# A change to a kernel

A Trainium2 kernel in raw Bass. Each change is traced through the code before it is run; then its result is given, and at the end why.

## The inputs

From the reference program:

~~~python
D_MODEL = 1024
BATCH = 1
SEQ = 512
DEPTH = 1
SSM_HEADDIM = 64
SSM_HEADS = 16
SSM_INNER = SSM_HEADS * SSM_HEADDIM
SSM_GROUPS = 2
SSM_HPG = SSM_HEADS // SSM_GROUPS
SSM_STATE = 64
CONV_K = 4
CHUNK = 128
CONV_DIM = SSM_INNER + 2 * SSM_GROUPS * SSM_STATE
ATT_HEADS = 8
ATT_HEADDIM = 128
ATT_INNER = ATT_HEADS * ATT_HEADDIM
Q_BLOCK = 128
N_BRANCHES = 2
EPS = 1e-6
IN_SPLITS = (SSM_INNER, CONV_DIM, SSM_HEADS, ATT_INNER, ATT_INNER, ATT_INNER, ATT_INNER, ATT_HEADS, N_BRANCHES * D_MODEL)
IN_COLS = int(sum(IN_SPLITS))
DEPTH_2 = 2
N_A = DEPTH_2 // 2
N_B = DEPTH_2 - N_A
N_HEADS = 16
HEAD_DIM = D_MODEL // N_HEADS
CONV_W = 31
FFN_DIM = 2816
FFN_CONV_W = 3
PLE_DIM = 256
LN_EPS = 1e-5
DN_ALPHA = (2.0 * DEPTH_2) ** 0.25
DN_BETA = (8.0 * DEPTH_2) ** -0.25
_drawn_inputs = setup_inputs
def setup_inputs(seed=0):
    out = dict(first_inputs(seed))
    for name, value in second_inputs(seed + 1).items():
        if name != "x":
            out[name + "_2"] = value
    return out
def setup_inputs(seed=0):
    import zlib
    import numpy as np
    out = dict(_drawn_inputs(seed))
    spreads = {}
    factors = {'b_ada': 8.0,
     'norm_w': 4.372,
     'conv_b': 25.32,
     'd_skip': 200.0,
     'ssm_norm_w': 6.897,
     'b_gate': 29.973,
     'a_pw1_b_2': 8.0,
     'a_dw_b_2': 6.556,
     'a_ln_g_2': 75.281,
     'a_ln_b_2': 70.806,
     'a_pw2_b_2': 24.338,
     'ffn_conv_b_2': 8.0}
    for name, (base, spread) in spreads.items():
        noise = np.random.default_rng([zlib.crc32(name.encode()), seed]).standard_normal(out[name].shape)
        drawn = base * np.exp(spread * noise) if base else spread * noise
        out[name] = __import__('jax').numpy.asarray(drawn.astype(out[name].dtype))
    for name, factor in factors.items():
        out[name] = (out[name] * factor).astype(out[name].dtype)
    return out
~~~

## The kernel

This version passes the check below. Parts that the changes do not touch are left out, as marked.

~~~python
from contextlib import ExitStack
import numpy as np
import concourse.bass as bass
from concourse import mybir
F32 = mybir.dt.float32
F32R = mybir.dt.float32r
BF16 = mybir.dt.bfloat16
ACT = mybir.ActivationFunctionType
ALU = mybir.AluOpType
AX_X = mybir.AxisListType.X
P = 128
D = 1024
T = 512
KC = D // P
NT = T // P
# ... lines 16 to 22 left out
SB_HEADS, SB_DIM = 16, 64
# ... lines 24 to 49 left out
V_GROUPS, V_S = 2, 2
V_BANKS = (4, 0)
STAGES = [("xbc", XBC_C // 2), ("q", 4), ("z", 4), ("k", 4), ("ssm_out", 8), ("v", 4), ("za", 4), ("att_out", 8),
          ("w_out", 4), ("pw1", 8), ("pw2", 4), ("gate0", 4), ("up0", FC), ("down0", 4 * DOWN_S),
          ("q1", 4), ("k1", 4), ("v1", 4), ("wo", 4), ("gate1", 4), ("up1", FC), ("down1", 4 * DOWN_S)]
SLOT0, GROUP0 = {}, {}
_g = _b = 0
for _name, _n in STAGES:
    SLOT0[_name], GROUP0[_name] = _g, _b
    _g += _n
    _b += _n // DOWN_S + 1 if _name.startswith("down") else V_GROUPS if _name in ("v", "v1") else _n
NSLOTS = _g
COUNT = dict(STAGES)
# ... lines 63 to 71 left out
class Step:
    def __init__(self, first, turn=0):
        self.first, self.turn = first, turn
    def val(self, mul=1, add=0):
        return mul * self.first + add + 2 * mul * self.turn
    def half(self, mul=1, add=0):
        return (mul * self.first + add) // 2 + mul * self.turn
    def odd(self, mul=1, add=0):
        return (mul * self.first + add) % 2
class Chain:
    def __init__(self, eng, sem):
        self.eng, self.sem, self.base, self.k = eng, sem, 0, 0
    def did(self, ins):
        ins.then_inc(self.sem, 1)
        self.k += 1
    def settle(self, but=0):
        self.eng.wait_ge(self.sem, self.base + self.k - but)
def steps(eng, chain, n, per, body, head=0, tail=0):
    tail += (n - head - tail) % 2
# ... lines 91 to 96 left out
    for i in range(head):
        one(Step(i))
    turns = (n - head - tail) // 2
    if turns > 0:
        with eng.Fori(0, turns) as t:
            for i in range(2):
                one(Step(head + i, t))
# ... lines 104 to 107 left out
def build(nc, w, w_ada, w_gate, c_row, w_small, w_ple, p_t, x_t, par, out):
    with ExitStack() as ctx:
        KB = 1024
        base = (nc.sbuf_base + 31) // 32 * 32
        def at(name, kb, shape, dt=F32):
            return nc.alloc_sbuf_tensor_at(name, shape, dt, offset=base + int(kb * KB))
        def sem(name):
            return ctx.enter_context(nc.semaphore(name))
# ... lines 116 to 121 left out
        A = 96
# ... lines 123 to 161 left out
        ML = at("ML", A + 20, [P, KC, T], F32R)
        SBC = sum(T - P * k for k in range(NT))
        KS = at("KS", A + 0, [P, SB_HEADS, T], F32R)
        QHH = at("QHH", A + 32, [P, SB_HEADS, T], F32R)
        QL = at("QL", A + 64, [P, KC, T], F32R)
        VTOK = at("VTOK", A + 80, [P, NT, D])
        SYH = at("SYH", A + 0, [P, KC, T], F32R)
        SYL = at("SYL", A + 64, [P, KC, T], F32R)
# ... lines 170 to 175 stand in the diff
        CV = at("CV", A + 20, [P, KC, T])
        DG = at("DG", A + 36, [P, 2, QUADS + 1, P])
        HS = at("HS", A + 44, [P, 2, 4, HSW])
        M0S = at("M0S", 192, [P, T])
        ACCV = at("ACCV", A + 84, [P, 2, 2, HT])
        SQV = at("SQV", A + 88, [P, 2, T])
        FH = at("FH", A + 0, [P, FC, T], F32R)
# ... lines 183 to 222 left out
        PS = ctx.enter_context(nc.psum_tensor("PS", [P, 8, T], F32))
# ... lines 224 to 242 left out
        w_hi, w_lo = sem("w_hi"), sem("w_lo")
        slot_done = sem("slot_done")
        tok_done = sem("tok_done")
        bank_free = sem("bank_free")
# ... lines 247 to 268 left out
        hs_in = [sem("hs_in0"), sem("hs_in1")]
        i32_ready, dg_ready, cp_ps, cv_ready, cv_sum = (sem(s) for s in (
            "i32_ready", "dg_ready", "cp_ps", "cv_ready", "cv_sum"))
        sele_ready = sem("sele_ready")
        cst_ready, csp_ps, csx_hi, csx_lo = sem("cst_ready"), sem("csp_ps"), sem("csx_hi"), sem("csx_lo")
        ple_in, ple_hi, ple_lo, pg_ready, pg_used = (sem(s) for s in (
            "ple_in", "ple_hi", "ple_lo", "pg_ready", "pg_used"))
        gc_ready, sl_ready, ff_hi, ff_lo = (sem(s) for s in ("gc_ready", "sl_ready", "ff_hi", "ff_lo"))
# ... lines 277 to 282 stand in the diff
        s01_ready, m0_ps, d_ready, lsq_ready, lsq_used = (sem(s) for s in (
            "s01_ready", "m0_ps", "d_ready", "lsq_ready", "lsq_used"))
        half_done, st_acc, lst_ps, shift_sq, var_ready, lstd_ready = (sem(s) for s in (
            "half_done", "st_acc", "lst_ps", "shift_sq", "var_ready", "lstd_ready"))
        first_cen = sem("first_cen")
        cm_ps, cm_copy, cv_moved, cv_sq, cv_sq_sum = (sem(s) for s in (
            "cm_ps", "cm_copy", "cv_moved", "cv_sq", "cv_sq_sum"))
        cm_done, mr_ready, pool_lt = sem("cm_done"), sem("mr_ready"), sem("pool_lt")
# ... lines 291 to 293 left out
        LN_AFTER = {"w_out": 0, "conv": 1, "pw2": 2, "down0": 3, "wo": 4, "down1": 5}
        SHIFT_OF = {"conv": 0, "pw2": 1, "down0": 2, "wo": 3, "down1": 4}
        SQ_OF = {"w_out": 0, "pw2": 1, "down0": 2, "wo": 3, "down1": 4}
        S01_OF = {"pw2": 0, "down0": 1, "wo": 2, "down1": 3}
        D0 = {"w_out": 0, "pw2": 2, "down0": 5, "wo": 8, "down1": 11}
# ... lines 299 to 302 left out
        def pair(t, p, cc=slice(0, T)):
            return t[:, 2 * p:2 * p + 2, cc]
        def per_group(stage):
            return DOWN_S if stage.startswith("down") else 1
        def last_bank(stage):
            return 2 * ((GROUP0[stage] + COUNT[stage] // per_group(stage) - (per_group(stage) == 1)) % 2)
        SIG0, _n = {}, 0
        for s in ("ssm_out", "att_out", "pw1", "gate0", "gate1"):
            SIG0[s] = _n
            _n += COUNT[s]
        K_PART = [range(0), range(0, 4), range(4, 8), range(0)]
        GATE_LAG = 3
        FIRST_LO = True
# ... lines 316 to 321 stand in the diff
        def _(pool):
            own = Chain(pool, pool_own)
            own.did(nc.gpsimd.memset(IDENT[:], 0.0))
            own.did(nc.gpsimd.memset(IDB[:], 0.0))
            own.did(nc.gpsimd.memset(M_FOX[:], 0.0))
            own.did(nc.gpsimd.memset(M_SB[:], 0.0))
            own.did(nc.gpsimd.memset(M_SSM[:], 0.0))
            own.did(nc.gpsimd.memset(TRI[:], -1.0))
# ... lines 330 to 354 left out
            def weight_lo(g):
                pool.wait_ge(w_hi, g + 1)
                pool.wait_ge(w_lo, g)
                nc.gpsimd.tensor_tensor(WL[:, g % 2], RAW[:, g % 2], WH[:, g % 2].bitcast(F32),
                                        ALU.subtract).then_inc(w_lo, 1)
# ... lines 360 to 414 left out
            for stage in ("pw2", "down0", "wo"):
# ... lines 416 to 425 left out
        def _(sp):
            sp.dma_start(PAR[:], par).then_inc(par_in, 16)
            for p in (0, 2):
                sp.dma_start(pair(X, p), pair(x_t, p)).then_inc(x_in[p], 16)
            sp.dma_start(RAW[:, 0], w[0]).then_inc(raw_in[0], 16)
            for m in range(1, KC, 2):
                sp.dma_start(ADA[m][:], w_ada[m]).then_inc(ada_in[m], 16)
            sp.dma_start(SWR[:], w_small).then_inc(sw_in, 16)
            for g in (2, 3):
                sp.wait_ge(w_lo, g - 1)
                sp.dma_start(RAW[:, g % 2], w[g]).then_inc(raw_in[g % 2], 16)
            sp.wait_ge(ada_ready, KC // 2)
            sp.dma_start(GA[:], w_gate).then_inc(gate_in, 16)
            def load(g):
                sp.wait_ge(w_lo, g - 1)
                sp.dma_start(RAW[:, g % 2], w[g]).then_inc(raw_in[g % 2], 16)
            def loads(g0, g1):
                with sp.Fori(0, (g1 - g0) // 2) as t:
                    for i in range(2):
                        sp.wait_ge(w_lo, 2 * t + (g0 + i - 1))
                        sp.dma_start(RAW[:, (g0 + i) % 2], w[2 * t + (g0 + i)]).then_inc(raw_in[(g0 + i) % 2], 16)
                if (g1 - g0) % 2:
                    load(g1 - 1)
            def stack(m):
                sp.wait_ge(bank_free, GROUP0["pw1"] + m + 1)
                if m >= 2:
                    sp.wait_ge(cp_ps, m - 1)
                for g in range(4):
                    rows_g = HC[32 * g:32 * g + 32, m, 0:HSW]
                    shifted = bass.AP(rows_g.tensor, rows_g.offset, [list(rows_g.ap[0]), [1, TAPS], [1, HSW]])
                    sp.dma_start(HS[:, m % 2, g, :], shifted).then_inc(hs_in[m % 2], 16)
            loads(4, SLOT0["pw1"] + 2)
            for m in range(KC):
                load(SLOT0["pw1"] + 2 + m)
                stack(m)
            loads(SLOT0["pw2"] + 2, NSLOTS)
            for n, (h, p) in enumerate(((0, 0), (0, 1), (0, 2), (1, 0), (0, 3), (1, 1), (1, 2), (1, 3))):
                sp.wait_ge(out_ready, 2 * (n + 1))
                sp.dma_start(pair(out, p, cols(h)), pair(X, p, cols(h))).then_inc(out_done, 16)
            sp.wait_ge(out_done, 16 * KC)
        @block.tensor
        def _(pe):
            own = None
            def product(ps, wh, wl, xh, xl, start, stop, skip=False):
                nc.tensor.matmul(ps, wh, xh, start=start, stop=False, skip_group_check=skip)
                nc.tensor.matmul(ps, wh, xl, start=False, stop=False, skip_group_check=skip)
                return nc.tensor.matmul(ps, wl, xh, start=False, stop=stop, skip_group_check=skip)
            def slot(s, stage, units, ready=None, last=True, mul=1, part=0, ks=KC, midway=None):
# ... lines 474 to 476 left out
                pe.wait_ge(w_lo, s.val(mul, g0 + 1))
                if part == 0 and not (isinstance(s.val(), int) and s.val(1, GROUP0[stage]) < 2):
                    pe.wait_ge(bank_free, s.val(1, GROUP0[stage] - 1))
                for k in range(ks):
                    if ready:
                        pe.wait_ge(ready[0], ready[1](k))
# ... lines 483 to 488 left out
                mm.then_inc(slot_done, 1)
            def gemm(stage, units, ready=None):
                def one(s):
                    first = isinstance(s.val(), int) and s.val() == 0
                    slot(s, stage, units, ready if first else None)
                steps(pe, None, COUNT[stage], 0, one, head=2 if stage == "xbc" else 1 if ready else 0)
            def slot_step(i, stage, units):
                j, k = divmod(i, KC)
                p, b = (SLOT0[stage] + j) % 2, (GROUP0[stage] + j) % 2
                if k == 0:
                    pe.wait_ge(w_lo, SLOT0[stage] + j + 1)
                    pe.wait_ge(bank_free, GROUP0[stage] + j - (0 if stage == "za" and j == 0 else 1))
                for u, (xh, xl) in enumerate(units):
                    n = u * KC + k
                    mm = product(PS[:, 2 * b + u, :], WH[:, p, n, :], WL[:, p, n, :], xh[:, k, :], xl[:, k, :], k == 0,
                                 k == KC - 1)
                if k == KC - 1:
                    mm.then_inc(slot_done, 1)
# ... lines 507 to 517 stand in the diff
                    for c in range(NT):
                        cc = slice(c * P, (c + 1) * P)
                        ps = PS[:, V_BANKS[g] + c, :]
                        for kk in range(kp):
                            k = kp * part + kk
                            wh, wl = WH[:, p, NT * kk:NT * kk + NT, :], WL[:, p, NT * kk:NT * kk + NT, :]
                            nc.tensor.matmul(ps, H[:, k, cc], wh, start=k == 0, stop=False)
                            nc.tensor.matmul(ps, H[:, k, cc], wl, start=False, stop=False)
                            mm = nc.tensor.matmul(ps, L[:, k, cc], wh, start=False, stop=k == KC - 1)
                        if part == V_S - 1 and c < NT - 1:
                            mm.then_inc(tok_done, 1)
                    mm.then_inc(slot_done, 1)
# ... lines 530 to 546 left out
            def last_slot(stage, units, ready=None):
                per = per_group(stage)
                j = COUNT[stage] - 1
# ... lines 550 to 552 left out
                group = GROUP0[stage] + COUNT[stage] // per - (per == 1)
                pe.wait_ge(w_lo, g + 1)
                pe.wait_ge(bank_free, group - 1)
                for h in range(2):
# ... lines 557 to 564 left out
                    mm.then_inc(half_done if h == 0 else slot_done, 1)
            def first_slot(stage, after, units, stats_midway):
                g, b = SLOT0[stage], GROUP0[stage] % 2
                pe.wait_ge(w_lo, g + 1)
                pe.wait_ge(bank_free, GROUP0[stage] - 1)
# ... lines 570 to 579 left out
                mm.then_inc(slot_done, 1)
            def mixed(stage, units, ready=None, after=None):
                for j in range(COUNT[stage] - 1):
# ... lines 583 to 585 left out
                    slot(Step(j), stage, units, ready if j == 0 else None,
# ... lines 587 to 597 left out
            for k in range(KC):
                pe.wait_ge(h_ready, k + 1)
                for j in range(2):
                    if k == 0:
                        pe.wait_ge(w_lo, j + 1)
# ... lines 603 to 606 left out
                    if k == KC - 1:
                        mm.then_inc(slot_done, 1)
# ... lines 609 to 644 left out
            def b_tokens():
                pe.wait_ge(xc_ready, COUNT["xbc"])
# ... lines 647 to 649 left out
            def cb():
                pe.wait_ge(bt_ready, 1)
                for c in range(NT):
                    cc = slice(c * P, (c + 1) * P)
                    for g in range(SSM_GROUPS):
                        r = slice(g * SSM_N, (g + 1) * SSM_N)
                        mm = nc.tensor.matmul(PS[:, 4 + g, cc], XC[r, KC, cc], XC[r, KC + 1, cc], start=True, stop=True)
# ... lines 657 to 675 left out
            pe.wait_ge(xc_ready, COUNT["xbc"] - 1)
# ... lines 677 to 720 left out
            def y(i):
# ... lines 722 to 728 left out
                for c in range(NT):
                    cc = slice(c * P, (c + 1) * P)
                    for u in range(2):
                        h = 2 * i + u
                        mm = nc.tensor.matmul(PS[u * 64:u * 64 + 64, 4 + i % 2, cc], XD[:, c, h * 64:h * 64 + 64],
                                              MT[:, h % 4, cc], start=c == 0, stop=True, skip_group_check=True)
                    for u in range(2 if c else 0):
                        mm = nc.tensor.matmul(PS[u * 64:u * 64 + 64, 4 + i % 2, cc],
                                              ST[g * 64:g * 64 + 64, c - 1, (r + u) * 64:(r + u) * 64 + 64],
                                              CE[g * 64:g * 64 + 64, r + u, cc], start=False, stop=True,
# ... lines 739 to 749 left out
            for j in range(COUNT["k"]):
# ... lines 751 to 754 left out
            token_major("v")
            def logits(i):
                h, qb = divmod(i, NT)
                n = (qb + 1) * P
                if i < 2:
                    pe.wait_ge(bank_free, GROUP0["v"] + 1)
# ... lines 761 to 832 left out
            mixed("pw2", (ylh, ylh), after="conv")
            def feed_forward(layer, mix):
                gate = f"gate{layer}"
                def ple(j):
                    if j == 1:
                        pe.wait_ge(bank_free, GROUP0[gate])
# ... lines 839 to 853 left out
                for j in range(1, COUNT[gate]):
# ... lines 855 to 859 left out
                for j in range(COUNT[down] // DOWN_S):
                    for part in range(DOWN_S):
                        pe.wait_ge(ff_lo, FC * layer + min(KC * (part + 1), FC))
                        if j == 3 and part == DOWN_S - 1:
                            last_slot(down, ((FH, FL), (FH, FL)))
                        else:
                            slot(Step(j), down, ((FH, FL), (FH, FL)), mul=DOWN_S, part=part, ks=min(KC, FC - part * KC),
                                 last=part == DOWN_S - 1 - (j == 3),
                                 midway=(lambda: ln_shift(down)) if j == 1 and part == 0 else None)
            feed_forward(0, "pw2")
            first_slot("q1", "down0", (hl, hl), True)
# ... lines 871 to 885 stand in the diff
                    nc.tensor.matmul(reg[kc], KS[:, h, kc * P:(kc + 1) * P], QHH[:, h, kc * P:T], start=kc != 3,
                                     stop=True, skip_group_check=True)
                for kc in order:
                    nc.tensor.matmul(reg[kc], KS[r, h, kc * P:(kc + 1) * P], QL[r, c, kc * P:T], start=False,
                                     stop=True, skip_group_check=True)
                for kc in order:
# ... lines 892 to 902 stand in the diff
                            pe.wait_ge(ready, 2 * h + 2)
                        for jc in range(kc, NT):
                            o = SB_OFF[kc] + (jc - kc) * P
                            w = T - jc * P
                            lhs = TRIR[:, 0:P] if kc == jc else TRIR[:, P:P + 1].to_broadcast([P, P])
                            mm = nc.tensor.matmul(flat[:, o:o + w], lhs, ex[:, SB_OFF[jc]:SB_OFF[jc] + w],
                                                  start=False, stop=True, skip_group_check=True)
                mm.then_inc(tri_done, 1)
            def sb_values(h, kcs):
                if kcs[0] == 0:
                    pe.wait_ge(a_ready, h + 2)
                    if h >= 2:
                        pe.wait_ge(so_lo, h)
                for kc in kcs:
                    for u in range(2):
                        mm = nc.tensor.matmul(PS[u * 64:u * 64 + 64, 4 * u + 3, kc * P:T],
                                              VTOK[:, kc, (h + u) * 64:(h + u) * 64 + 64],
                                              AW[AW_OF[h + u]][:, SB_OFF[kc]:SB_OFF[kc] + T - kc * P], start=kc == 0,
                                              stop=True, skip_group_check=True)
# ... lines 922 to 928 stand in the diff
                if i >= 3 and i % 2:
                    sb_values(i - 3, (0,))
                if i >= 4 and i % 2 == 0:
                    sb_values(i - 4, (1, 2, 3))
            sb_values(SB_HEADS - 2, (1, 2, 3))
            mixed("wo", ((SYH, SYL), (SYH, SYL)), (so_lo, lambda k: max(2 * k + 2, SB_HEADS - 1)))
            feed_forward(1, "wo")
            ln_stats("down1", 1)
        @block.scalar
        def _(act):
            own = Chain(act, act_own)
            a = nc.scalar.activation
            tables = nc.scalar.preload_act_table_set
            def split_hi(s, mul, g):
                if isinstance(s.val(), int) and s.val(mul, g) >= NSLOTS:
                    return
                p = s.odd(mul, g)
                act.wait_ge(raw_in[p], 16 * s.half(mul, g) + 16)
                if not (isinstance(s.val(), int) and s.val(mul, g) < 2):
                    act.wait_ge(slot_done, s.val(mul, g - 1))
                a(WH[:, p], RAW[:, p], ACT.Copy).then_inc(w_hi, 1)
            def slots(stage, body, per=0, tail=0, head=0, split_first=True):
                g0 = SLOT0[stage]
                def one(s):
                    if split_first or not (isinstance(s.val(), int) and s.val() == 0):
                        split_hi(s, 1, g0 + 1)
                    body(s, s.odd(1, GROUP0[stage]))
                steps(act, own, COUNT[stage], per, one, tail=tail, head=head)
            def evacuated(s, stage):
                act.wait_ge(slot_done, s.val(1, SLOT0[stage] + 1))
            def squares(src, ready):
                tables("sqrt_and_others")
                for p in range(NP):
                    ready(p)
# ... lines 963 to 967 left out
                a(TT[:, 3, :], NB, ACT.Sqrt, bias=EPS_RMS).then_inc(std_ready, 1)
            def norm_hi(n, dst, hi, bias=None, func=ACT.Identity, ms=range(KC)):
                for m in ms:
                    act.wait_ge(t_ready, KC * n + m + 1)
                    if bias is None:
                        a(hi[:, m, :], dst[:, m, :], ACT.Copy).then_inc(hi_ready, 1)
                    else:
                        a(hi[:, m, :], dst[:, m, :], func, bias=bias(m))
                        a(dst[:, m, :], dst[:, m, :], func, bias=bias(m)).then_inc(hi_ready, 1)
# ... lines 977 to 983 left out
            tables("silu_and_others")
# ... lines 985 to 989 left out
            tables("natural_log_exp_and_others")
# ... lines 991 to 994 left out
            own.did(a(TT[:, 3, :], NB, ACT.Ln, bias=EPS_RMS))
            own.settle()
            a(RSTD, TT[:, 3, :], ACT.Exp, scale=-0.5).then_inc(rstd_ready, 1)
            split_hi(Step(0), 1, 0)
            split_hi(Step(0), 1, 1)
            for m in range(KC):
# ... lines 1001 to 1005 left out
                a(H[:, m, :], XN[:, m, :], ACT.Identity, bias=ADAV[:, m:m + 1], scale=GX[:, m:m + 1])
                a(XN[:, m, :], XN[:, m, :], ACT.Identity, bias=ADAV[:, m:m + 1],
                  scale=GX[:, m:m + 1]).then_inc(hi_ready, 1)
            tables("silu_and_others")
            split_hi(Step(0), 1, 2)
            split_hi(Step(0), 1, 3)
# ... lines 1012 to 1017 left out
            def xbc(j):
                act.wait_ge(bank_free, GROUP0["xbc"] + j + 1)
# ... lines 1020 to 1023 left out
            tables("natural_log_exp_and_others")
            a(AEXP[:], col("a_log", 0, SSM_HEADS), ACT.Exp).then_inc(aexp_ready, 1)
            split_hi(Step(0), 1, 4)
            gate_sums(range(0, 6))
            act.wait_ge(dt_u, 2)
            a(ET[:], ET[:], ACT.Exp).then_inc(dt_e, 1)
            act.wait_ge(dt_w, 1)
            a(LN1[:], W1[:], ACT.Ln).then_inc(dt_l, 1)
            gate_sums(range(6, KC))
            split_hi(Step(0), 1, 5)
            act.wait_ge(dt_x, 1)
            a(DDT[:], DDT[:], ACT.Exp).then_inc(dt_d, 1)
            tables("silu_and_others")
            xbc(2)
            split_hi(Step(0), 1, 6)
# ... lines 1039 to 1042 left out
            tables("exp_and_others")
            act.wait_ge(bt_ps, 1)
            a(BTOK[:].rearrange("p c n -> p (c n)"), PS[:, 4, :], ACT.Copy).then_inc(bt_ready, 1)
            split_hi(Step(0), 1, 7)
# ... lines 1047 to 1049 left out
            for r in range(HPG):
                act.wait_ge(e_ps, r + 1)
                a(EL[:, r, :], PS[:, 6 + r % 2, P - 1::P], ACT.Exp)
                a(CE[:, r, :], PS[:, 6 + r % 2, :], ACT.Exp).then_inc(e_exp, 1)
            def copy(stage, dst, m0, scale):
                def body(s, p):
                    evacuated(s, stage)
                    act.wait_ge(bank_free, s.val(1, GROUP0[stage]))
                    a(rows(dst, s.val(2, m0), 2), PS[:, 2 * p:2 * p + 2, :], ACT.Copy,
                      scale=scale).then_inc(bank_free, 1)
# ... lines 1060 to 1064 left out
            for h in range(SSM_HEADS):
                if h % KC == 1:
                    split_hi(Step(2 + h // KC), 1, SLOT0["q"] + 1)
# ... lines 1068 to 1070 left out
                a(MT[:, h % 4, :], MT[:, h % 4, :], ACT.Exp).then_inc(seg_exp, 1)
            def z(s, p):
                evacuated(s, "z")
                act.wait_ge(bank_free, s.val(1, GROUP0["z"]))
                a(rows(ZS, s.val(2), 2), PS[:, 2 * p:2 * p + 2, :], ACT.Silu).then_inc(bank_free, 1)
            tables("silu_and_others")
            q_copy(Step(3), (GROUP0["q"] + 3) % 2)
            act.wait_ge(y_ps, KC)
            slots("z", z)
            def gates(stage, bias0, name):
                def body(s, p):
                    evacuated(s, stage)
# ... lines 1083 to 1101 stand in the diff
                split_hi(Step(j), 1, SLOT0["k"] + 1)
                if j == 0:
                    squares(XC, lambda p: act.wait_ge(yz_ready, 2 * p + 2))
                else:
                    norm_hi(N_SSM, XC, YHS, ms=K_PART[j])
                copy("k", QK, KC, 1.0)(Step(j), (GROUP0["k"] + j) % 2)
            tables("sigmoid_and_others")
            slots("ssm_out", gates("ssm_out", 0, "b_gate"))
            slots("v", v_copy("v", VTOK_F, 0), head=COUNT["v"])
            tables("exp_and_others")
# ... lines 1112 to 1119 left out
            def za(j):
                act.wait_ge(slot_done, SLOT0["za"] + j + 1)
                act.wait_ge(bank_free, GROUP0["za"] + j)
                b = (GROUP0["za"] + j) % 2
                a(ZA[:, 2 * j:2 * j + 2, :], PS[:, 2 * b:2 * b + 2, :], ACT.Silu).then_inc(bank_free, 1)
# ... lines 1125 to 1127 left out
            def half_hi(g, half):
                u = slice(KC * half, KC * half + KC)
                if half == 0:
                    act.wait_ge(raw_in[g % 2], 16 * (g // 2) + 16)
                    act.wait_ge(slot_done, g - 1)
# ... lines 1133 to 1135 left out
            for i in range(n + 2):
# ... lines 1137 to 1141 left out
                if i < n:
# ... lines 1143 to 1146 left out
                    a(TT[:, i % 4, 0:w_], PS[:, 4 + i % 2, 0:w_], ACT.Exp, bias=STAT[:, 0, i:i + 1],
# ... lines 1148 to 1153 left out
            za(COUNT["za"] - 1)
            for m in range(FOX_HEADS - GATE_LAG + 1, FOX_HEADS):
                gated_hi(m)
            tables("sigmoid_and_others")
# ... lines 1158 to 1161 left out
            slots("att_out", att_out)
            def ln_squares(stage, p):
# ... lines 1164 to 1166 left out
                else:
                    act.wait_ge(bank_free, GROUP0[stage] + p + 1)
# ... lines 1169 to 1177 left out
            def rms_std(stage, h):
                act.wait_ge(lst_ps, 2 * LN_AFTER[stage] + h + 1)
                own.did(a(VAR[:, h], PS[:, 4 + h, HT:T], ACT.Ln, bias=EPS_RMS))
                own.settle()
                a(PS[:, 4 + h, HT:T], VAR[:, h], ACT.Exp, scale=-0.5).then_inc(lstd_ready, 1)
# ... lines 1183 to 1186 left out
            split_hi(Step(0), 1, g0 + 1)
            split_hi(Step(0), 1, g0 + 2)
            ln_squares("w_out", 0)
            split_hi(Step(0), 1, g0 + 3)
            ln_squares("w_out", 1)
            split_hi(Step(0), 1, g0 + 4)
            tables("natural_log_exp_and_others")
# ... lines 1194 to 1202 left out
            split_hi(Step(0), 1, SLOT0["pw1"] + 1)
# ... lines 1204 to 1212 left out
            tables("sigmoid_and_others")
# ... lines 1214 to 1230 left out
            def pw1(m):
# ... lines 1232 to 1237 left out
                split_hi(Step(0), 1, SLOT0["pw1"] + m + 2)
# ... lines 1239 to 1248 left out
            tables("natural_log_exp_and_others")
# ... lines 1250 to 1255 left out
            def ln_std(stage, h):
# ... lines 1257 to 1261 left out
                own.did(a(VAR[:, h], VAR[:, h], ACT.Ln, bias=EPS_LN))
                own.settle()
                act.wait_ge(first_cen, 2 * SHIFT_OF[stage] + h + 1)
                a(PS[:, 4 + h, HT:T], VAR[:, h], ACT.Exp, scale=-0.5).then_inc(lstd_ready, 1)
                if stage == "down1":
                    a(MR[:, h, 1, :], VAR[:, h], ACT.Exp, scale=-0.5).then_inc(mr_ready, 1)
            def ln_out(stage, h, p, g, b):
                act.wait_ge(lt_ready, 2 * NP * LN_AFTER[stage] + NP * h + p + 1)
                for m in (2 * p, 2 * p + 1):
                    own.did(a(X[:, m, cols(h)], X[:, m, cols(h)], ACT.Identity, bias=b(m), scale=g(m)))
                own.settle()
                a(pair(H, p, cols(h)), pair(X, p, cols(h)), ACT.Copy).then_inc(lhi_ready, 1)
            def conv_out(h, p):
                act.wait_ge(lt_ready, 2 * NP * LN_AFTER["conv"] + NP * h + p + 1)
                for m in (2 * p, 2 * p + 1):
                    own.did(a(CV[:, m, cols(h)], CV[:, m, cols(h)], ACT.Silu, bias=col("ln_b", m), scale=col("ln_g", m)))
# ... lines 1278 to 1281 left out
            tables("silu_and_others")
# ... lines 1283 to 1286 left out
            def mixed(stage, ahead=lambda: None):
                g0 = SLOT0[stage]
                if stage != "pw2":
                    split_hi(Step(0), 1, g0 + 1)
                split_hi(Step(0), 1, g0 + 2)
                ln_squares(stage, 0)
                split_hi(Step(0), 1, g0 + 3)
# ... lines 1294 to 1296 left out
                split_hi(Step(0), 1, g0 + 4)
                tables("natural_log_exp_and_others")
                ln_half_squares(stage, 0)
                ln_std(stage, 0)
            mixed("pw2")
            def feed_forward(layer, mix):
# ... lines 1303 to 1315 left out
                split_hi(Step(0), 1, SLOT0[f"gate{layer}"] + 1)
# ... lines 1317 to 1323 left out
                def gate_body(s, p):
                    evacuated(s, gate)
                    act.wait_ge(bank_free, s.val(1, GROUP0[gate]))
                    a(TT[:, 0:2, :], PS[:, 2 * p:2 * p + 2, :], ACT.Sigmoid).then_inc(sig_ready, 1)
                tables("sigmoid_and_others")
                slots(gate, gate_body, head=COUNT[gate], split_first=False)
                up = f"up{layer}"
                def up_body(s, p):
                    act.wait_ge(gc_ready, s.val(1, FC * layer + 1))
                    a(TT[:, p, :], TT[:, 3, :], ACT.Silu).then_inc(sl_ready, 1)
                    act.wait_ge(bank_free, s.val(1, GROUP0[up] + 1))
                    a(rows(FH, s.val(), 1), TT[:, 3:4, :], ACT.Copy).then_inc(ff_hi, 1)
                tables("silu_and_others")
                slots(up, up_body)
                down = f"down{layer}"
                g0 = SLOT0[down]
                for n in range(DOWN_S + 1):
                    split_hi(Step(0), 1, g0 + n + 1)
                ln_squares(down, 0)
                for n in range(DOWN_S + 1, 2 * DOWN_S + 1):
                    split_hi(Step(0), 1, g0 + n + 1)
                ln_squares(down, 1)
                for n in range(2 * DOWN_S + 1, 3 * DOWN_S + 1):
                    split_hi(Step(0), 1, g0 + n + 1)
                ln_squares(down, 2)
                split_hi(Step(0), 1, g0 + 3 * DOWN_S + 2)
                tables("natural_log_exp_and_others")
                split_hi(Step(0), 1, g0 + 4 * DOWN_S)
                ln_half_squares(down, 0)
                ln_std(down, 0)
            feed_forward(0, "pw2")
# ... lines 1355 to 1369 left out
                ins.then_inc(qk_hi, 1)
            def k1_hi(s, p):
                evacuated(s, "k1")
                for u in range(2):
                    ins = a(KS[64 * u:64 * u + 64, 4 * s.first + u:4 * s.first + 4:2, :],
                            PS[64 * u:64 * u + 64, 2 * p:2 * p + 2, :], ACT.Copy)
                ins.then_inc(qk_hi, 1)
            act.wait_ge(w_hi, SLOT0["q1"] + 2)
# ... lines 1378 to 1387 stand in the diff
                a(AW[AW_OF[h]][:], flat, ACT.Exp).then_inc(a_ready, 1)
            def sb_out_hi(h):
                pb = (h % 2) * 64
# ... lines 1391 to 1406 stand in the diff
                    sb_out_hi(h)
            act.wait_ge(so_lo, SB_HEADS)
            load_ple(1)
            mixed("wo", lambda: split_ple_hi(1))
            feed_forward(1, "wo")
            def finished(h, p):
                if p == NP - 1 or (h, p) == (0, NP - 2):
                    act.wait_ge(pool_lt, 1 if (h, p) == (0, NP - 2) else 2 + h)
                else:
                    act.wait_ge(lt_ready, 2 * NP * LN_AFTER["down1"] + (NP - 2) * h + p + 1)
                for m in (2 * p, 2 * p + 1):
                    a(X[:, m, cols(h)], X[:, m, cols(h)], ACT.Identity, bias=col("out_b", KC + m),
# ... lines 1419 to 1430 left out
        def _(dve):
            own = Chain(dve, dve_own)
            v = nc.vector
            def split_lo(s, mul, g):
                if isinstance(s.val(), int) and s.val(mul, g) >= NSLOTS:
# ... lines 1436 to 1438 left out
                v.tensor_tensor(WL[:, p], RAW[:, p], WH[:, p].bitcast(F32), ALU.subtract).then_inc(w_lo, 1)
            def slots(stage, body, per=0, tail=0, head=0, split_first=True):
                g0 = SLOT0[stage]
                def one(s):
                    if split_first or not (isinstance(s.val(), int) and s.val() == 0):
                        split_lo(s, 1, g0 + 1)
                    body(s, s.odd(1, GROUP0[stage]))
                steps(dve, own, COUNT[stage], per, one, tail=tail, head=head)
            def evacuated(s, stage, mul=1, more=0):
                dve.wait_ge(slot_done, s.val(mul, SLOT0[stage] + 1 + more))
            def free(s, stage, ins):
                ins.then_inc(bank_free, 1)
            def earlier_free(s, stage):
                dve.wait_ge(bank_free, s.val(1, GROUP0[stage]))
# ... lines 1453 to 1533 left out
            dve.wait_ge(w_lo, 3)
# ... lines 1535 to 1634 left out
            slots("z", lambda s, p: None)
            for j in range(COUNT["k"]):
                split_lo(Step(j), 1, SLOT0["k"] + 1)
                if j == 0:
                    for m in range(KC):
                        dve.wait_ge(bank_free, GROUP0["z"] + m // 2 + 1)
# ... lines 1641 to 1650 left out
            slots("ssm_out", ssm_out)
            slots("v", lambda s, p: None)
            n = NT * FOX_HEADS
            def gated(m):
                dve.wait_ge(bank_free, GROUP0["za"] + m // 2 + 1)
# ... lines 1656 to 1662 left out
            def half_lo(g, half):
# ... lines 1664 to 1667 left out
                if half:
                    ins.then_inc(w_lo, 1)
# ... lines 1670 to 1704 left out
            def att_out(s, p):
# ... lines 1706 to 1709 left out
                dve.wait_ge(bank_free, s.val(1, GROUP0["att_out"] + 1))
# ... lines 1711 to 1715 left out
            slots("att_out", att_out)
# ... lines 1717 to 1739 left out
            def w_out(j):
                bank = 2 * ((GROUP0["w_out"] + j) % 2)
                dve.wait_ge(slot_done, SLOT0["w_out"] + j + 1)
# ... lines 1743 to 1746 left out
                ins.then_inc(bank_free, 1)
            def w_out_half(h):
                if h == 0:
                    dve.wait_ge(half_done, SQ_OF["w_out"] + 1)
                else:
                    dve.wait_ge(slot_done, SLOT0["w_out"] + COUNT["w_out"])
# ... lines 1753 to 1757 left out
            def rms_scale(h, p):
                own.settle()
                ins = None
                for m in (2 * p, 2 * p + 1):
                    if ins and (h, p) == (0, 1):
                        ins.then_inc(bank_free, 1)
# ... lines 1764 to 1790 left out
            def pw1(s):
# ... lines 1792 to 1798 left out
                dve.wait_ge(bank_free, s.val(1, GROUP0["pw1"] + 1))
# ... lines 1800 to 1849 left out
            steps(dve, own, KC - 1, DW_K - PE_TAPS + 1, pw1, head=3)
# ... lines 1851 to 1879 left out
            def ln_front(stage, first=1.0, ahead=lambda: None):
# ... lines 1881 to 1886 left out
                def group(j):
# ... lines 1888 to 1893 left out
                    ins.then_inc(bank_free, 1)
                    dve.wait_ge(bank_free, b0 + j + 1)
                own.settle()
                if stage == "pw2":
                    dve.wait_ge(w_lo, g0 + 2)
                else:
                    splits(0, per)
                dve.wait_ge(slot_done, g0 + per)
                group(0)
# ... lines 1903 to 1913 left out
                dve.wait_ge(slot_done, g0 + 2 * per)
                group(1)
# ... lines 1916 to 1921 left out
                dve.wait_ge(slot_done, g0 + 3 * per)
                group(2)
# ... lines 1924 to 1928 left out
                if per > 1:
                    splits(3 * per + 1, 4 * per - 1)
                    dve.wait_ge(slot_done, g0 + 4 * per - 1)
                    group(3)
                    splits(4 * per - 1, 4 * per)
            def ln_half(stage, h):
# ... lines 1935 to 1937 left out
                else:
                    dve.wait_ge(slot_done, SLOT0[stage] + COUNT[stage])
# ... lines 1940 to 1942 left out
            def ln_half_chunks(stage, h):
# ... lines 1944 to 1946 left out
                if h:
                    ins.then_inc(bank_free, 1)
                    dve.wait_ge(bank_free, GROUP0[stage] + COUNT[stage] // per + (per > 1))
# ... lines 1950 to 1996 left out
            ln_front("pw2")
            def feed_forward(layer, mix):
                ln_back(mix)
                gate = f"gate{layer}"
                def gate_body(s, p):
                    dve.wait_ge(sig_ready, s.val(1, SIG0[gate] + 1))
                    dve.wait_ge(pg_used, s.val(1, COUNT[gate] * layer + 1))
# ... lines 2004 to 2007 left out
                slots(gate, gate_body, per=1, head=COUNT[gate])
# ... lines 2009 to 2034 left out
                slots(up, up_body, per=FCONV_K - 1, head=1)
                ln_front(f"down{layer}")
            feed_forward(0, "pw2")
# ... lines 2038 to 2040 left out
            dve.wait_ge(slot_done, g - 1)
# ... lines 2042 to 2053 left out
            def k1_lo(s, p):
                dve.wait_ge(qk_hi, COUNT["q1"] + s.first + 1)
                for u in range(2):
                    r, other = slice(64 * u, 64 * u + 64), slice(64 - 64 * u, 128 - 64 * u)
                    hs = slice(4 * s.first + u, 4 * s.first + 4, 2)
                    ins = v.tensor_tensor(KS[other, hs, :], PS[r, 2 * p:2 * p + 2, :], KS[r, hs, :].bitcast(F32),
                                          ALU.subtract)
                free(s, "k1", ins)
            slots("q1", q1_lo, head=COUNT["q1"], split_first=False)
            slots("k1", k1_lo, head=COUNT["k1"])
# ... lines 2064 to 2071 stand in the diff
                        dve.wait_ge(sz_exp, 2 * i + n + 1)
# ... lines 2073 to 2082 stand in the diff
                    dve.wait_ge(so_hi, h + 1)
                    v.tensor_tensor(SYL[pb:pb + 64, h // 2, :], PS[pb:pb + 64, 4 * (h % 2) + 3, :],
                                    SYH[pb:pb + 64, h // 2, :].bitcast(F32), ALU.subtract).then_inc(so_lo, 1)
            ln_front("wo", ALPHA, lambda: split_ple_lo(1))
            feed_forward(1, "wo")
            ln_last("down1")
def _unit(w, m, k0=0):
    blk = w[k0 * P:(k0 + KC) * P, m * P:(m + 1) * P]
# ... lines 2091 to 2093 left out
def _slots(i):
# ... lines 2095 to 2100 left out
    def tokens(a):
        blocks = a.reshape(V_S, KC // V_S, P, V_GROUPS, NT, P).transpose(3, 0, 2, 1, 4, 5)
        return [tuple(np.split(blocks[g, s].reshape(P, 2 * KC, P), 2, axis=1))
                for g in range(V_GROUPS) for s in range(V_S)]
# ... lines 2105 to 2113 left out
    return np.stack(out).reshape(NSLOTS, P, 2 * KC * P)
# ... lines 2115 to 2162 left out
~~~

## The check

Each version is built for the chip and then run in the instruction-level simulator with its race detector on. The run must end, and the outputs must be finite and agree with the reference within bounds. A version can fail by a data race, a semaphore race, a deadlock, NaN or inf, wrong values, a read of memory that it has not written, or a refusal by the build. The simulator fills memory that was never written with NaN and refuses most reads of bytes that still belong to an earlier tile.

## Change 1, to the kernel above

~~~diff
--- before.py
+++ after.py
@@ -170,6 +170,8 @@
         EX = [at(f"EX{i}", o, [P, SBC]) for i, o in enumerate((16, 21))]
         AW = [at(f"AW{i}", o, [P, SBC]) for i, o in enumerate((192, A + 32, A + 42, A + 37, A + 2))]
         AW_OF = [4 if h == 2 else h % 4 for h in range(SB_HEADS)]
+        EXS = at("EXS", 188, [P, SBC])
+        EXHS = at("EXHS", 193, [P, SBC], F32R)
         EXH = [at(f"EXH{i}", 26 + 5 * i, [P, SBC], F32R) for i in range(2)]
         EXL = [at(f"EXL{i}", 36 + 5 * i, [P, SBC], F32R) for i in range(2)]
         HC = at("HC", A + 0, [P, KC, PAD + T])
@@ -277,6 +279,7 @@
         tri_ready = sem("tri_ready")
         sz_ps, sz_exp, sp_ready, sp_hi, sp_lo = (sem(s) for s in (
             "sz_ps", "sz_exp", "sp_ready", "sp_hi", "sp_lo"))
+        tok_free = sem("tok_free")
         tri_done, a_ready, sb_pv = (sem(s) for s in ("tri_done", "a_ready", "sb_pv"))
         so_hi, so_lo = sem("so_hi"), sem("so_lo")
         qk_hi = sem("qk_hi")
@@ -316,6 +319,9 @@
         def ple_bank(layer, j):
             return 2 * ((GROUP0[f"gate{layer}"] + 1) % 2) if j % 2 else 6
         SB_OFF = {0: 0, 1: T, 3: T + 3 * P, 2: 2 * T}
+        def sb_bank(h):
+            b = 4 * ((h + 1) % 2)
+            return PS[:, b:b + 3, :].rearrange("p b t -> p (b t)")
         SB_PARTS = (slice(T, SBC), slice(0, T))
         block = ctx.enter_context(nc.Block())
         @block.gpsimd
@@ -507,11 +513,13 @@
             hl, ylh = (H, L), (YH, YL)
             def normed(n):
                 return h_ready, lambda k: KC * n + k + 1
-            def token_major(stage):
+            def token_major(stage, before_last=lambda: None):
                 kp = KC // V_S
                 for j in range(COUNT[stage]):
                     g, part = divmod(j, V_S)
                     p = (SLOT0[stage] + j) % 2
+                    if j == COUNT[stage] - 1:
+                        before_last()
                     pe.wait_ge(w_lo, SLOT0[stage] + j + 1)
                     if g == 1 and part == 0:
                         pe.wait_ge(bank_free, GROUP0[stage])
@@ -871,15 +879,16 @@
             for j in range(1, COUNT["q1"]):
                 slot(Step(j), "q1", (hl, hl))
             gemm("k1", (hl, hl))
-            token_major("v1")
             def zs(h):
                 pb, c = (h % 2) * 64, h // 2
                 r = slice(pb, pb + 64)
                 if h == 0:
-                    pe.wait_ge(bank_free, GROUP0["v1"] + V_GROUPS)
+                    pe.wait_ge(bank_free, GROUP0["v1"] + 1)
+                if h == 1:
+                    pe.wait_ge(tok_free, 1)
                 if h >= 2:
                     pe.wait_ge(a_ready, h - 1)
-                flat = PS[:, 4 * (h % 2):4 * (h % 2) + 3, :].rearrange("p b t -> p (b t)")
+                flat = sb_bank(h)
                 order = (0, 1, 3, 2)
                 reg = {kc: flat[:, SB_OFF[kc]:SB_OFF[kc] + T - kc * P] for kc in order}
                 for kc in order:
@@ -892,11 +901,12 @@
                     mm = nc.tensor.matmul(reg[kc][:, 0:P], IDB[:], M_SB[:], start=False, stop=True,
                                           skip_group_check=True)
                 mm.then_inc(sz_ps, 1)
+            token_major("v1", lambda: zs(0))
             def tri(h):
                 if h == 0:
                     pe.wait_ge(tri_ready, 1)
-                flat = PS[:, 4 * (h % 2):4 * (h % 2) + 3, :].rearrange("p b t -> p (b t)")
-                for ex, ready in ((EXH[h % 2], sp_hi), (EXL[h % 2], sp_lo)):
+                flat = sb_bank(h)
+                for ex, ready in ((EXH[h % 2] if h else EXHS, sp_hi), (EXL[h % 2], sp_lo)):
                     pe.wait_ge(ready, 2 * h + 1)
                     for kc in (1, 2, 3, 0):
                         if kc == 0:
@@ -922,7 +932,7 @@
                 if kcs[-1] == NT - 1:
                     mm.then_inc(sb_pv, 1)
             for i in range(SB_HEADS + 2):
-                if i < SB_HEADS:
+                if 1 <= i < SB_HEADS:
                     zs(i)
                 if 1 <= i <= SB_HEADS:
                     tri(i - 1)
@@ -1083,19 +1093,23 @@
                     a(TT[:, p, :], PS[:, 2 * p + 1, :], ACT.Sigmoid,
                       bias=dcol(name, s.val(1, bias0))).then_inc(sig_ready, 1)
                 return body
-            def v_copy(stage, vtok, group):
+            def v_copy(stage, vtok, group, before_last=lambda: None):
                 def body(s, p):
                     g, part = divmod(s.first, V_S)
                     if part < V_S - 1:
                         return
                     if g == 0:
                         act.wait_ge(bank_free, GROUP0[stage])
+                    else:
+                        before_last()
                     for c in range(NT):
                         if c < NT - 1:
                             act.wait_ge(tok_done, (NT - 1) * (group + g) + c + 1)
                         else:
                             evacuated(s, stage)
                         ins = a(vtok[:, c, g * T:(g + 1) * T], PS[:, V_BANKS[g] + c, :], ACT.Copy)
+                        if stage == "v1" and g == 1 and c == NT - 2:
+                            ins.then_inc(tok_free, 1)
                     ins.then_inc(bank_free, 1)
                 return body
             for j in range(COUNT["k"]):
@@ -1378,10 +1392,24 @@
             slots("q1", q1_hi, head=COUNT["q1"], split_first=False)
             slots("k1", k1_hi, head=COUNT["k1"])
             act.wait_ge(bank_free, GROUP0["v1"])
-            slots("v1", v_copy("v1", VTOK, V_GROUPS), head=COUNT["v1"])
-            tables("natural_log_exp_and_others")
+            def soft(i):
+                ex = EX[i % 2] if i else EXS
+                act.wait_ge(sz_ps, i + 1)
+                if i >= 2:
+                    act.wait_ge(sp_lo, 2 * i - 2)
+                own.did(a(ex[:], sb_bank(i)[:, 0:SBC], ACT.Exp))
+                own.settle()
+                for cc in SB_PARTS:
+                    a(ex[:, cc], ex[:, cc], ACT.Ln, bias=1.0).then_inc(sz_exp, 1)
+            def soft_first():
+                tables("natural_log_exp_and_others")
+                soft(0)
+            v1_copy = v_copy("v1", VTOK, V_GROUPS, soft_first)
+            for j in range(COUNT["v1"]):
+                split_hi(Step(j), 1, SLOT0["v1"] + 1)
+                v1_copy(Step(j), 0)
             def weights(h):
-                flat = PS[:, 4 * (h % 2):4 * (h % 2) + 3, :].rearrange("p b t -> p (b t)")[:, 0:SBC]
+                flat = sb_bank(h)[:, 0:SBC]
                 act.wait_ge(tri_done, h + 1)
                 if h >= 4:
                     act.wait_ge(sb_pv, (h - 4) // 2 + 1)
@@ -1391,16 +1419,8 @@
                 act.wait_ge(sb_pv, h // 2 + 1)
                 a(SYH[pb:pb + 64, h // 2, :], PS[pb:pb + 64, 4 * (h % 2) + 3, :], ACT.Copy).then_inc(so_hi, 1)
             for i in range(SB_HEADS + 2):
-                if i < SB_HEADS:
-                    ex = EX[i % 2]
-                    flat = PS[:, 4 * (i % 2):4 * (i % 2) + 3, :].rearrange("p b t -> p (b t)")[:, 0:SBC]
-                    act.wait_ge(sz_ps, i + 1)
-                    if i >= 2:
-                        act.wait_ge(sp_lo, 2 * i - 2)
-                    own.did(a(ex[:], flat, ACT.Exp))
-                    own.settle()
-                    for cc in SB_PARTS:
-                        a(ex[:, cc], ex[:, cc], ACT.Ln, bias=1.0).then_inc(sz_exp, 1)
+                if 1 <= i < SB_HEADS:
+                    soft(i)
                 if 1 <= i <= SB_HEADS:
                     weights(i - 1)
                 for h in (i - 4, i - 3) if i >= 4 and i % 2 == 0 else (i - 3, i - 2) if i == SB_HEADS + 1 else ():
@@ -2064,8 +2084,8 @@
             slots("v1", lambda s, p: None)
             for i in range(SB_HEADS + 2):
                 if i < SB_HEADS:
-                    flat = PS[:, 4 * (i % 2):4 * (i % 2) + 3, :].rearrange("p b t -> p (b t)")[:, 0:SBC]
-                    ex = EX[i % 2]
+                    flat = sb_bank(i)[:, 0:SBC]
+                    ex, exh = (EX[i % 2], EXH[i % 2]) if i else (EXS, EXHS)
                     if i >= 2:
                         dve.wait_ge(tri_done, i - 1)
                     for n, cc in enumerate(SB_PARTS):
@@ -2073,10 +2093,12 @@
                         v.scalar_tensor_tensor(ex[:, cc], ex[:, cc], 20.0, flat[:, cc], ALU.min,
                                                ALU.max).then_inc(sp_ready, 1)
                         dve.wait_ge(sp_ready, 2 * i + n + 1)
-                        v.tensor_copy(EXH[i % 2][:, cc], ex[:, cc]).then_inc(sp_hi, 1)
+                        v.tensor_copy(exh[:, cc], ex[:, cc]).then_inc(sp_hi, 1)
+                    if i == 0:
+                        dve.wait_ge(slot_done, SLOT0["v1"] + COUNT["v1"])
                     for n, cc in enumerate(SB_PARTS):
                         dve.wait_ge(sp_hi, 2 * i + n + 1)
-                        v.tensor_tensor(EXL[i % 2][:, cc], ex[:, cc], EXH[i % 2][:, cc].bitcast(F32),
+                        v.tensor_tensor(EXL[i % 2][:, cc], ex[:, cc], exh[:, cc].bitcast(F32),
                                         ALU.subtract).then_inc(sp_lo, 1)
                 for h in (i - 4, i - 3) if i >= 4 and i % 2 == 0 else (i - 3, i - 2) if i == SB_HEADS + 1 else ():
                     pb = (h % 2) * 64
~~~

### Trace

1. The diff in order.
- It adds EXS at 188 KB and EXHS at 193 KB, each [P, SBC].
- It adds the semaphore tok_free and the helper sb_bank(h), which swaps the bank parity.
- PE: token_major gets a before_last hook. zs(0) now runs inside token_major("v1"), waits on bank_free GROUP0["v1"]+1, and zs(1) waits on tok_free. tri(0) reads EXHS. The main loop's zs starts at 1.
- ACT: v_copy gets a hook and the tok_free increment. soft(0) runs before the g = 1 copies and writes EXS. weights uses sb_bank.
- DVE: trip 0 uses EXS and EXHS, and waits on slot_done before EXL.

2. Banks. sb_bank(0) starts at 4*((0+1)%2) = 4, so it covers banks 4 to 6. sb_bank(1) covers 0 to 2, and sb_bank(2) covers 4 to 6 again. V_BANKS = (4, 0): v1 group 0 uses banks 4 to 7 and group 1 uses banks 0 to 3. Can zs(0) overwrite group 0 before it is copied? The g = 0 body ends with `ins.then_inc(bank_free, 1)` after its c = 3 copy, and zs(0) waits for `GROUP0["v1"] + 1`. ACT issues the four copies in FIFO order, so banks 4 to 7 are free.

3. zs(1) writes banks 0 to 2, which hold group 1 chunks c = 0, 1, 2. `if stage == "v1" and g == 1 and c == NT - 2` puts tok_free on the c = 2 copy, and ACT reaches it after c = 0 and 1. Bank 3, chunk c = 3, is first reused by sb_values. That waits `a_ready, h + 2`, which weights raises after the copies on the same engine. PSUM reuse is ordered.

4. Is there a cycle? With XBC_C // 2 = 5, FC = 22 and DOWN_S = 3 from the dimensions, SLOT0["v1"] = 103 and SLOT0["wo"] = 107. PE at j = 3 issues zs(0), then waits w_lo 107, for slot 106. The split for slot 106 is made on ACT at j = 2. The trip j = 3 splits slot 107 first and waits slot_done 106, which PE meets after j = 2. Then soft(0) waits sz_ps 1, which needs only bank_free from the j = 1 body. DVE walks `slots("v1", lambda s, p: None)` before trip 0, so its splits come first, then its slot_done 107 wait, which PE meets without DVE's trip 0. No wait closes a ring. After the removed `pe.wait_ge(bank_free, GROUP0["v1"] + V_GROUPS)`, zs(1) has tok_free instead.

5. H and L. PE still reads `H[:, k, cc]` and `L[:, k, cc]` in the last v1 slot. The new names keep EX and EXH out of use during trip 0. EXL[0] is written only after slot_done 107, which is `SLOT0["v1"] + COUNT["v1"]`. soft(1) writes EX[1] after sz_ps 2, raised by matmuls behind all of v1 on PE; the Trainium skill's TensorE page says matmuls start and complete in program order. Whatever of H and L lies under those names is protected.

6. Bytes of the new names. SBC = 512+384+256+128 = 1280 floats = 5120 bytes, or 5 KB. EXS covers 188 to 193 KB and EXHS 193 to 198 KB, both above the same base. AW[0] covers 192 to 197 KB. Does `a(AW[AW_OF[h]][:], flat, ACT.Exp)` at h = 0 overwrite live data? It waits tri_done 1, and tri(0) had waited for sp_hi and sp_lo. Both the PE reads of EXHS and the DVE reads of EXS are finished. This overlap is closed.

7. The other neighbour is `VTOK = at("VTOK", A + 80, [P, NT, D])` with A = 96. It covers 176 to 192 KB, 4 KB per chunk c. Chunk 3 is 188 to 192 KB: columns 0 to 511 at 188 to 190, columns 512 to 1023 at 190 to 192. EXS elements 0 to 511 lie on the first half, elements 512 to 1023 on the second. Is VTOK live while EXS is used?

8. ACT order for v1:
- j = 1 (g = 0) copies c = 0..3 into `vtok[:, c, 0:512]`; c = 3 writes 188 to 190 KB.
- j = 3 (g = 1) calls before_last(), so soft(0) writes `ex[:]` = EXS over 188 to 193 KB and raises sz_exp to 1 and 2.
- Then c = 0..3 of g = 1 are copied; c = 3 writes `vtok[:, 3, 512:1024]`, 190 to 192 KB, after evacuated (slot_done 107).

The g = 0 values of token chunk 3, for heads 0 to 7, are overwritten by soft(0) and no printed line writes them back. sb_values(0) later reads `VTOK[:, 3, ...]` with kc = 3.

9. DVE beside it. On sz_exp 1, with n = 0 and cc = 512:1280, it runs scalar_tensor_tensor reading and writing `ex[:, cc]`, then tensor_copy reading it into EXHS. After slot_done 107 it subtracts, reading EXS again. ACT's c = 3 copy to 190 to 192 KB waits only on tok_done and slot_done, both raised by PE. Nothing on ACT waits for sp_ready, sp_hi or sp_lo before that copy, and nothing on DVE waits for the copy. Both the ACT copy and the DVE subtract become ready on the same slot_done 107. The two engines thus touch EXS elements 512 to 1023 with no ordering edge, a write against reads and a write. The Trainium skill's overview page says engines are independent unless a semaphore stands between them.

10. Could another wait order them through PE? The next PE step that needs DVE's trip 0 is tri(0), after the last v1 slot, so it cannot lie before ACT's c = 3 copy. The first ACT wait that covers it is tri_done in weights(0), after the copy. In the other direction, DVE's first waits after the copy come in trip 1, through sz_exp 3. The pair stays open on every schedule.

11. Ranking. Banks, counts, H/L protection and the AW[0] overlap hold. EXS lies on VTOK chunk 3. This gives an unordered ACT write against DVE accesses, and it also destroys half of that chunk of v1. The race detector meets the overlap during the run, before outputs are compared. The forecast is a data race, with wrong values behind it.

Verdict before the run: it fails with a data race (chance of passing: 4 in 100).

### Result

The version read memory that it had not written, or went out of bounds.

~~~text
RuntimeError: Attempt to read data for sbuf tensor EXS_118 (id: 75) accessed memory that's potentially conflicting with
  - VTOK_108 (line 113, 
~~~

## Trying a fix

Step 9 found it: the refused read of EXS_118 fits DVE's subtract after ACT's c = 3 copy into VTOK_108; the message is cut after line 113. EXS needs bytes outside VTOK: AW[0]'s, 192 to 197 KB. EXHS would overlap them, so trip 0 takes EXH[0] after slot_done.

~~~diff
--- before.py
+++ after.py
@@ -171,6 +171,5 @@
         AW = [at(f"AW{i}", o, [P, SBC]) for i, o in enumerate((192, A + 32, A + 42, A + 37, A + 2))]
         AW_OF = [4 if h == 2 else h % 4 for h in range(SB_HEADS)]
-        EXS = at("EXS", 188, [P, SBC])
-        EXHS = at("EXHS", 193, [P, SBC], F32R)
+        EXS = at("EXS", 192, [P, SBC])
         EXH = [at(f"EXH{i}", 26 + 5 * i, [P, SBC], F32R) for i in range(2)]
         EXL = [at(f"EXL{i}", 36 + 5 * i, [P, SBC], F32R) for i in range(2)]
@@ -907,5 +906,5 @@
                     pe.wait_ge(tri_ready, 1)
                 flat = sb_bank(h)
-                for ex, ready in ((EXH[h % 2] if h else EXHS, sp_hi), (EXL[h % 2], sp_lo)):
+                for ex, ready in ((EXH[h % 2], sp_hi), (EXL[h % 2], sp_lo)):
                     pe.wait_ge(ready, 2 * h + 1)
                     for kc in (1, 2, 3, 0):
@@ -2086,5 +2085,5 @@
                 if i < SB_HEADS:
                     flat = sb_bank(i)[:, 0:SBC]
-                    ex, exh = (EX[i % 2], EXH[i % 2]) if i else (EXS, EXHS)
+                    ex, exh = EX[i % 2] if i else EXS, EXH[i % 2]
                     if i >= 2:
                         dve.wait_ge(tri_done, i - 1)
@@ -2094,7 +2093,7 @@
                                                ALU.max).then_inc(sp_ready, 1)
                         dve.wait_ge(sp_ready, 2 * i + n + 1)
+                        if (i, n) == (0, 0):
+                            dve.wait_ge(slot_done, SLOT0["v1"] + COUNT["v1"])
                         v.tensor_copy(exh[:, cc], ex[:, cc]).then_inc(sp_hi, 1)
-                    if i == 0:
-                        dve.wait_ge(slot_done, SLOT0["v1"] + COUNT["v1"])
                     for n, cc in enumerate(SB_PARTS):
                         dve.wait_ge(sp_hi, 2 * i + n + 1)
~~~

EXS now ends at 197 KB and never meets VTOK. AW[0] overwrites it only after tri_done 1, behind both sp_lo increments. EXH[0] is written after slot_done 107, when PE has finished with H and L, and PE needs no DVE trip 0 before that count. ACT still runs soft(0) ahead of the last copies. The main risk is a left-out tensor still live at 192 KB this early, or a second fault behind the first. Chance of passing: 84 in 100.

The patched version passed the check.

The run bears out the new place of EXS, with no refusal left; the patched version was not run on a chip. The patch cures the fault but gives up EXHS and the high copies beside v1's last slot. The wait also holds back the second `scalar_tensor_tensor`, which needs only EXS and PSUM; running both before the wait would restore that. That nothing live lay at 192 KB rested on left-out lines, among them the uses of `M0S`, which is placed there too; the run raised no objection. The placement of H and L against `EXH[0]` is left out as well.

## Why change 1 failed

The deciding rule is the check's own: most reads of bytes that still belong to another tile are refused. That DVE's subtract is the refused read is only likely, since the printed part of the message names no instruction. Before the change, trip 0 used `EX[0]` at 16 KB, outside VTOK, and `zs(0)` waited for `GROUP0["v1"] + V_GROUPS`, so every v1 copy came first.

A chip would be harmed: by the addresses and ACT's own order, `soft(0)` destroys columns 0 to 511 of VTOK chunk 3, which `sb_values` reads later.

The trace in hindsight. Steps 7 to 10 reached the overlap; step 11 went wrong in how it would be reported: "The race detector meets the overlap during the run". It assumed the unordered pair would be flagged as a race. Asking which name could have written last before DVE's subtract would have pointed to the refusal of the read. Step 9 is right that no edge orders the two, so the race is real too, but the message does not report it.

The second fault, the loss of the g = 0 values of token chunk 3 for heads 0 to 7, is absent from the patched version: EXS starts at 192 KB, where VTOK ends.

To carry over. When a scratch buffer placed by address is used earlier than before, compare its byte range with every buffer live over that time. Where another name writes inside the range between the scratch buffer's last write of those bytes and its last read of them, expect this simulator's ownership refusal, and a race too if nothing orders that write against the scratch buffer's accesses.
